# A change to a kernel

A Trainium2 kernel in Tile. Each change is traced through the code before it is run; then its result is given, and at the end why.

## The inputs

From the reference program:

~~~python
D_MODEL = 1024
BATCH = 1
SEQ = 1024
DEPTH = 2
N_A = DEPTH // 2
N_B = DEPTH - N_A
EXPAND = 2
A_WIDTH = EXPAND * D_MODEL
POOL_WINDOWS = (2, 4, 8, 16)
N_POOL_GROUPS = len(POOL_WINDOWS)
GROUP_WIDTH = A_WIDTH // N_POOL_GROUPS
HEAD_DIM = 64
N_HEADS = D_MODEL // HEAD_DIM
N_KV_HEADS = max(1, N_HEADS // 8)
GQA_GROUPS = N_HEADS // N_KV_HEADS
B_WIDTH = N_HEADS * HEAD_DIM
WINDOW = 128
BLOCK = 128
N_BUCKETS = 32
MAX_DISTANCE = 128
EPS = 1e-6
NEG_INF = -1e30
kernel_name = "yoco_pool_swa_sink_hybrid"
_drawn_inputs = setup_inputs
def setup_inputs(seed: int = 0) -> dict:
    key = jax.random.key(seed)
    ks = jax.random.split(key, 18)
    D, E, GW = D_MODEL, A_WIDTH, GROUP_WIDTH
    nrm = jax.random.normal
    f32 = jnp.float32
    return {
        "x": nrm(ks[0], (BATCH, SEQ, D), f32),
        "c": nrm(ks[1], (BATCH, D), f32),
        "norm_g": 1.0 + 0.05 * nrm(ks[2], (DEPTH, D), f32),
        "ada_w": 0.5 * D ** -0.5 * nrm(ks[3], (DEPTH, D, 3 * D), f32),
        "ada_b": 0.02 * nrm(ks[4], (DEPTH, 3 * D), f32),
        "a_w_in": D ** -0.5 * nrm(ks[5], (N_A, D, 2 * E), f32),
        "a_w_group": GW ** -0.5 * nrm(ks[6], (N_A, N_POOL_GROUPS, GW, GW), f32),
        "a_scale": 1.0 + 0.1 * nrm(ks[7], (N_A, E), f32),
        "a_w_out": E ** -0.5 * nrm(ks[8], (N_A, E, D), f32),
        "kv_norm_g": 1.0 + 0.05 * nrm(ks[9], (D,), f32),
        "kv_ada_w": 0.5 * D ** -0.5 * nrm(ks[10], (D, 2 * D), f32),
        "kv_ada_b": 0.02 * nrm(ks[11], (2 * D,), f32),
        "w_kv": D ** -0.5 * nrm(ks[12], (D, 2 * N_KV_HEADS * HEAD_DIM), f32),
        "b_w_in": D ** -0.5 * nrm(ks[13], (N_B, D, 2 * B_WIDTH), f32),
        "b_sinks": 0.5 * nrm(ks[14], (N_B, N_HEADS), f32),
        "b_w_out": B_WIDTH ** -0.5 * nrm(ks[15], (N_B, B_WIDTH, D), f32),
        "rel_bias": 0.5 * nrm(ks[16], (N_BUCKETS, N_HEADS), f32),
        "final_g": 1.0 + 0.05 * nrm(ks[17], (D,), f32),
    }
def setup_inputs(seed=0):
    import zlib
    import numpy as np
    out = dict(_drawn_inputs(seed))
    spreads = {}
    factors = {'norm_g': 3.9,
     'ada_b': 3.756,
     'a_scale': 2.896,
     'kv_norm_g': 8.0,
     'kv_ada_b': 8.0,
     'b_sinks': 64.0,
     'rel_bias': 3.267}
    for name, (base, spread) in spreads.items():
        noise = np.random.default_rng([zlib.crc32(name.encode()), seed]).standard_normal(out[name].shape)
        drawn = base * np.exp(spread * noise) if base else spread * noise
        out[name] = __import__('jax').numpy.asarray(drawn.astype(out[name].dtype))
    for name, factor in factors.items():
        out[name] = (out[name] * factor).astype(out[name].dtype)
    return out
~~~

## The kernel

This version passes the check below. Parts that the changes do not touch are left out, as marked.

~~~python
from contextlib import ExitStack
import numpy as np
import concourse.bacc as _bacc
import concourse.bass as bass
import concourse.tile as _tile
from concourse import mybir
from concourse.bass_utils import run_bass_kernel_spmd as _run
from concourse.masks import make_identity
from concourse._compat import with_exitstack
F32 = mybir.dt.float32
F32R = mybir.dt.float32r
AF = mybir.ActivationFunctionType
ALU = mybir.AluOpType
PSUM = bass.MemoryType.PSUM
P = 128
D = 1024
T = 1024
H = 512
KT = D // P
WINDOWS = (2, 4, 8, 16)
EPS = 1e-6
NEG = -1e30
PAD = 16
C_ADAB, C_NG, C_KVB, C_KVG, C_ASC, C_FG, C_SINK = 0, 48, 64, 80, 88, 104, 112
NPACK = 128
LAGS = (6.0, 6.0)
GAPS = (6.9, 6.9, 6.6, 6.6, 6.6, 6.6, 6.6, 6.6)
FIRST = 3.2
PREP = (2.6, 4.0, 2.5)
FINISH = (1.0, 0.5)
AFTER = (0.1, 0.8, 1.4)
STEP = (1.0, 1.75, 2.1)
LATE = 5
ADA = (0, 0, 0, 2, 4, 4, 4, 4, 4, 4, 1, 1, 1, 1, 0, 0)
STAGED = (0, 0, 0, 0, 0, 0, 1, 1, 2, 2, 1, 1, 1, 1, 1, 0)
ENDS = (0, 1, 3, 5, 7)
CONST_FILL = 44
SLOT_FILL = 32
@with_exitstack
def trunk(ctx, tc, xT, c, pack, ada_first, ada_rest, wu0_in, wg0_in, wa, wg, wao, wkv,
          wb, wbo, bias_in, outT):
    nc = tc.nc
    mm = nc.tensor.matmul
    cp = ctx.enter_context(tc.tile_pool(name="const", bufs=1))
    xp = ctx.enter_context(tc.tile_pool(name="xres", bufs=1))
    wp = ctx.enter_context(tc.tile_pool(name="wts", bufs=2))
    hp = ctx.enter_context(tc.tile_pool(name="hpool", bufs=8))
    sp = ctx.enter_context(tc.tile_pool(name="small", bufs=2))
    pp = ctx.enter_context(tc.tile_pool(name="psum", bufs=1, space=PSUM))
    kp = ctx.enter_context(tc.tile_pool(name="kept", bufs=1, space=bass.MemoryType.DRAM))
    BANKS = {"d": 4, "S": 2, "tp": 1, "o": 1}
    def bank(tag):
        return pp.tile([P, H], F32, tag=tag, name="ps_" + tag, bufs=BANKS[tag])
    pair_at = [1]
    def bank_pair():
        i = pair_at[0]
        pair_at[0] += 1
        return bank("d"), bank(("S", "tp", "S", "o")[i % 4])
    def half(q):
        return slice(q * H, (q + 1) * H)
    pk = cp.tile([P, NPACK], F32, name="pk")
    xt, xk = [], []
    def new_x():
        xt[:] = [xp.tile([P, 2, T], F32, tag="x", name="x", bufs=4) for _ in range(KT // 2)]
        xk[:] = [xt[k // 2][:, k % 2, :] for k in range(KT)]
    new_x()
    ident = cp.tile([P, P], F32, name="ident")
    make_identity(nc, ident)
    ones = cp.tile([P, 1], F32, name="ones")
    nc.vector.memset(ones, 1.0)
    invd = cp.tile([P, 1], F32, name="invd")
    nc.vector.memset(invd, 1.0 / D)
    mhalf = cp.tile([P, 8], F32, name="mhalf")
    nc.vector.memset(mhalf, -0.5)
    rcnt = cp.tile([P, 16], F32, name="rcnt")
    for i in range(16):
        nc.gpsimd.memset(rcnt[:, i:i + 1], float(np.float32(1.0) / np.float32(i + 1)))
    asch = cp.tile([P, 16], F32, name="asch")
    nsink = cp.tile([P, 16], F32, name="nsink")
    early = cp.tile([P, 1], F32, name="early")
    nc.scalar.activation(early, ones, AF.Exp)
    adac = cp.tile([P, 64], F32, name="adac")
    acol = cp.tile([P, 28], F32, name="acol")
    cp.tile([P, CONST_FILL], F32, name="fill")
    def split_w(raw):
        wh = wp.tile([P, 1024], F32R, tag="wh", name="wh")
        nc.scalar.copy(out=wh, in_=raw)
        wl = wp.tile([P, 1024], F32R, tag="wl", name="wl")
        nc.vector.tensor_sub(out=wl, in0=raw, in1=wh.bitcast(F32))
        return wh, wl
    def fetch(*srcs):
        r = []
        for src in srcs:
            r.append(wp.tile([P, 1024], F32, tag="raw", name="raw"))
            nc.sync.dma_start(r[-1], src)
        return r
    def load_w(src):
        return split_w(*fetch(src))
    kept_w, turns = {}, [0]
    def keep(key, hi, lo, queue=nc.sync):
        kept_w[key] = [kp.tile([P, 1024], F32, name="kw") for _ in range(2)]
        for dst, src in zip(kept_w[key], (hi, lo)):
            queue.dma_start(dst, src.bitcast(F32))
    def pair_tiles():
        tags = (("raw", "raw"), ("wh", "wl"), ("wh", "wl"))[turns[0] % 3]
        turns[0] += 1
        return [wp.tile([P, 1024], F32R, tag=t, name="w2") for t in tags]
    def rstd_stats(sq, n, more=None):
        st = bank("o")
        for i, t in enumerate((sq,) if more is None else (sq, more)):
            for j in range(n):
                mm(st[:, j:j + 1], t[:, j * P:(j + 1) * P], invd, start=i == 0 and j == 0,
                   stop=j == n - 1 and (i == 1 or more is None))
        v = sp.tile([P, 8], F32, tag="v", name="v")
        nc.vector.tensor_scalar_add(out=v[:, :n], in0=st[:, :n], scalar1=EPS)
        rs = sp.tile([P, 8], F32, tag="rs", name="rs")
        nc.gpsimd.tensor_tensor(out=rs[:, :n], in0=v[:, :n], in1=mhalf[:, :n], op=ALU.pow)
        return rs
    def rstd_spread(rs, n):
        bc = bank("tp")
        for j in range(n):
            mm(bc[:, j * P:(j + 1) * P], rs[:, j:j + 1].broadcast_to([P, P]), ident,
               start=True, stop=True)
        return bc
    sqh = [None, None]
    sq_t = {}
    def square_s(n, q):
        xs = xk[n][:, half(q)]
        if n == 0:
            sqh[q] = sp.tile([P, H], F32, tag="xn", name="sqh", bufs=5)
            nc.scalar.activation(sqh[q], xs, AF.Square)
        else:
            sq_t[n, q] = sp.tile([P, H], F32, tag="xn", name="sq", bufs=5)
            nc.scalar.activation(sq_t[n, q], xs, AF.Square)
    def square_a(n, q, add=None):
        if n:
            (add or nc.vector).tensor_add(out=sqh[q], in0=sqh[q], in1=sq_t.pop((n, q)))
    def square_add(n, q, add=None):
        square_s(n, q)
        square_a(n, q, add)
    def dense_mm(ps, w, off, acts, k, n):
        lh, ll = w[0][:, off + k * P:off + (k + 1) * P], w[1][:, off + k * P:off + (k + 1) * P]
        mm(ps, lh, acts(k, 0), start=k == 0, stop=False)
        mm(ps, lh, acts(k, 1), start=False, stop=False)
        mm(ps, ll, acts(k, 0), start=False, stop=k == n - 1)
    def passes(ps, w, off, acts, n, start=True, stop=True):
        for k in range(n):
            lh = w[0][:, off + k * P:off + (k + 1) * P]
            ll = w[1][:, off + k * P:off + (k + 1) * P]
            for s, (lhs, hl) in enumerate(((lh, 0), (lh, 1), (ll, 0))):
                for q, p in ps:
                    mm(p, lhs, acts(k, hl, q), start=start and k == 0 and s == 0,
                       stop=stop and k == n - 1 and s == 2)
    with ExitStack() as sa:
        ap = sa.enter_context(tc.tile_pool(name="apool", bufs=1))
        def tmp():
            return ap.tile([P, 2 * PAD + T], F32, tag="tmp", name="tmp", bufs=3)[:, :PAD + T]
        def unit(name, dtype=F32R, shape=(P, 2, 2, H)):
            return ap.tile(list(shape), dtype, tag="h", name=name, bufs=6)
        slots_at = []
        def slot(name):
            if not slots_at:
                slots_at.append(ap.tile([P, SLOT_FILL], F32, name="fill2"))
            return ap.tile([P, 2, H], F32R, tag="wo", name=name, bufs=4)
        dp = sa.enter_context(tc.tile_pool(name="dram", bufs=1, space=bass.MemoryType.DRAM))
        first_t = unit("first", F32, (P, 2, T))
        cact = ap.tile([P, T], F32, name="cact")
        nc.scalar.dma_start(cact[0:1, :], c)
        def ada_dot(raw, ca, col, bcol):
            nc.vector.tensor_tensor_reduce(
                out=raw, in0=raw, in1=ca, scale=0.5, scalar=pk[:, bcol:bcol + 1],
                op0=ALU.mult, op1=ALU.add, accum_out=adac[:, col:col + 1])
        rest_cols = ([(16 + i, C_ADAB + 16 + i) for i in range(8)]
                     + [(48 + i, C_KVB + i) for i in range(16)]
                     + [(24 + i, C_ADAB + 24 + i) for i in range(24)])
        rest_at = [0]
        def ada_step():
            if rest_at[0] < len(rest_cols):
                i = rest_at[0]
                raw = tmp()[:, :T]
                nc.sync.dma_start(raw, ada_rest[i])
                ada_dot(raw, cact, *rest_cols[i])
                rest_at[0] += 1
        def mod_scale(dst, sc, g, n=8):
            nc.vector.scalar_tensor_tensor(
                out=acol[:, dst:dst + n], in0=adac[:, sc:sc + n], scalar=1.0,
                in1=pk[:, g:g + n], op0=ALU.add, op1=ALU.mult)
        wgr = unit("wgr", F32, (P, 4, H))
        wgs = [hp.tile([P, 4, H], F32R, tag="h", name="wgs") for _ in range(2)]
        wus, w0 = [], [unit("w0") for _ in range(4)]
        second_t = ap.tile([P, 2, T], F32, tag="szu", name="second", bufs=1)
# ... lines 192 to 196 left out
        def fetch_c(ci, parts=(slice(0, T),)):
            nc.sync.dma_start(wgr[:, ci, :], wg0_in[ci])
            raws[ci] = wp.tile([P, 1024], F32, tag="raw", name="raw")
            for cols in parts:
                nc.sync.dma_start(raws[ci][:, cols], wu0_in[ci, :, cols])
        def fetch_x(q, ks):
            for k in ks:
                nc.sync.dma_start(xk[k][:, half(q)], xT[k * P:(k + 1) * P, half(q)])
        def fetch_ada(k):
            ads[k] = [wp.tile([P, T], F32, tag=t, name="ad") for t in ("wh", "wl")]
            for i in range(2):
                last = nc.sync.dma_start(ads[k][i], ada_first[k, :, i, :]).ins
            return last
        def split_wg(ci):
            nc.scalar.copy(out=wgs[0][:, ci, :], in_=wgr[:, ci, :])
            nc.gpsimd.tensor_sub(out=wgs[1][:, ci, :], in0=wgr[:, ci, :],
                                 in1=wgs[0][:, ci, :].bitcast(F32))
        def split_wu(ci, cols=slice(0, T)):
            if len(wus) <= ci:
                wus.append(hp.tile([P, 2, T], F32R, tag="h", name="wu"))
            w = wus[ci]
            nc.scalar.copy(out=w[:, 0, cols], in_=raws[ci][:, cols])
            nc.vector.tensor_sub(out=w[:, 1, cols], in0=raws[ci][:, cols],
                                 in1=w[:, 0, cols].bitcast(F32))
        def join_mm(m, ps, ci, passes=(0, 1, 2)):
            for s in passes:
                a, b = ((0, 0), (0, 1), (1, 0))[s]
                mm(ps, wus[ci][:, a, m * P:(m + 1) * P], wgs[b][:, ci, :],
                   start=ci == 0 and s == 0, stop=ci == 3 and s == 2)
        def joined_h(*ms):
            for m in ms:
                nc.scalar.copy(out=w0[m // 2][:, m % 2, 0, :], in_=jb[m])
        def joined_l(*ms):
            for m in ms:
                w = w0[m // 2][:, m % 2]
                nc.vector.tensor_sub(out=w[:, 1, :], in0=jb[m], in1=w[:, 0, :].bitcast(F32))
        def dots(k, i, gain=True):
            ada_dot(ads[k][i], cact, 8 * i + k, C_ADAB + 8 * i + k)
            if i and gain:
                gain_col(k)
        def gain_col(k):
            g = pk[:, C_NG + k:C_NG + k + 1]
            nc.scalar.activation(acol[:, k:k + 1], adac[:, 8 + k:9 + k], AF.Identity,
                                 bias=g, scale=g)
        blk, blk_k = {}, {}
        def block(k, q):
            c, i = k // 4, k % 4
            if (q, c) == (1, 0):
                if (k, q) not in blk_k:
                    t = slot("a21")
                    blk_k[k, q] = t[:, 0, :], t[:, 1, :]
            elif (k, q) not in blk_k:
                if (q, c, i // 2) not in blk:
                    blk[q, c, i // 2] = hp.tile([P, 2, 2, H], F32R, tag="h", name="ha")
                t = blk[q, c, i // 2]
                blk_k[k, q] = t[:, i % 2, 0, :], t[:, i % 2, 1, :]
            return blk_k[k, q]
        def first_parts(k, q):
            return (acol[:, k:k + 1], adac[:, k:k + 1], *block(k, q))
        def first_f(k, q):
            return xk[k][:, half(q)]
        def first_h(k, q):
            a, b, h, _ = first_parts(k, q)
            nc.vector.scalar_tensor_tensor(out=first_f(k, q), in0=first_f(k, q), scalar=a,
                                           in1=rbs[q], op0=ALU.mult, op1=ALU.mult)
            nc.scalar.activation(h, first_f(k, q), AF.Identity, bias=b, scale=1.0)
        def first_l(k, q):
            _, b, h, l = first_parts(k, q)
            nc.vector.scalar_tensor_tensor(out=l, in0=first_f(k, q), scalar=b,
                                           in1=h.bitcast(F32), op0=ALU.add, op1=ALU.subtract)
        psu = {}
        def first_mm(k, q, passes=(0, 1, 2)):
            if k == 0 and 0 in passes:
                for i in range(4):
                    psu[i, q] = bank(("d", ("tp", "o", "S", "S")[i])[q])
            order = [(s, i) for s in passes for i in range(4)]
            if (k, q) == (KT - 1, 1):
                order.sort(key=lambda e: e[1])
            for s, i in order:
                w, hl = ((0, 0), (1, 0), (0, 1))[s]
                mm(psu[i, q], w0[k // 2][:, k % 2, w, i * P:(i + 1) * P], block(k, q)[hl],
                   start=k == 0 and s == 0, stop=k == KT - 1 and s == 2)
        sq2 = [[t[:, 1, half(i)] for i in range(2)] for t in (first_t, second_t)]
        sqs = {}
        def squares(q, *ks):
            for n in ks:
                if n < 2:
                    sqs[n, q] = sq2[q][n]
                elif n % 2 == 0:
                    t = tmp()
                    sqs[n, q], sqs[n + 1, q] = t[:, half(0)], t[:, half(1)]
                nc.scalar.activation(sqs[n, q], xk[n][:, half(q)], AF.Square)
        def adds(q, *ks):
            for n in ks:
                s = sq2[q][n % 2]
                nc.vector.tensor_add(out=s, in0=s, in1=sqs[n, q])
        def fold(q):
            nc.vector.tensor_add(out=sq2[q][0], in0=sq2[q][0], in1=sq2[q][1])
            return sq2[q][0]
        ET = mybir.EngineType
        with tc.manual_schedule(engines={ET.PE, ET.Activation, ET.DVE, ET.Pool, ET.SP}):
            fetch_c(0, (half(0), half(1)))
            nc.sync.dma_start(pk, pack)
# ... lines 300 to 308 left out
            def warm(n):
                for _ in range(n):
                    mm(warm_bank[:, :P], ident, ident, start=True, stop=True)
            def join_all(ci, ms=range(6), s=(0, 1, 2)):
                for m in ms:
                    join_mm(m, jb[m], ci, s)
# ... lines 315 to 391 left out
            for k in (4, 1, 5, 2, 6, 3, 7):
                if k == 3:
                    first_raw = fetch(wa[16])
                if k != 4:
                    last_load = fetch_ada(k)
# ... lines 397 to 408 left out
        last = [next(i for i in reversed(traced) if i.engine == e)
                for e in (ET.Activation, ET.DVE, ET.Pool)] + [last_load]
        ring = [0]
        def next_bank():
            i = ring[0]
            ring[0] += 1
            return bank(("d", "tp", "d", "o", "d", "S", "d", "S")[i % 8])
        def gemm_full(w, off, acts, n):
            ps = next_bank(), next_bank()
            passes(list(enumerate(ps)), w, off, acts, n)
            return ps
        def shifted(name="u"):
            u = tmp()
            nc.gpsimd.memset(u[:, 0:PAD], 0.0)
            return u
        def pooled(g, u):
# ... lines 425 to 431 left out
            fix = ap.tile([P, 16], F32, tag="fix", name="fix", bufs=2)
# ... lines 433 to 442 left out
        def pool_split(g, ct, u):
            cur = pooled(g, u)
            p = pts[ct] = xp.tile([P, 2, T], F32R, tag="x", name="p", bufs=4)
            nc.scalar.copy(out=p[:, 0, :], in_=cur)
            nc.vector.tensor_sub(out=p[:, 1, :], in0=cur, in1=p[:, 0, :].bitcast(F32))
        sums_t = [[], [], [], []]
        def sum_part(i, j, hl):
            return sums_t[i][j // 2][:, j % 2, hl, :]
        def block_sums(j):
            if j % 2 == 0:
                for i in range(4):
                    sums_t[i].append(hp.tile([P, 2, 2, H], F32R, tag="h", name="hs") if i == 0
                                     else unit("hs"))
            f11, f21, f12, f22 = [first_f(4 * c + j, q) for c in range(2) for q in range(2)]
            b1, b2, bs = adac[:, j:j + 1], adac[:, 4 + j:5 + j], acol[:, 24 + j:25 + j]
# ... lines 458 to 462 left out
            for i, s, a, shift, b, op0, op1 in parts:
                if shift is None:
                    nc.vector.tensor_tensor(out=s, in0=a, in1=b, op=op1)
                else:
                    nc.vector.scalar_tensor_tensor(out=s, in0=a, scalar=shift, in1=b, op0=op0,
                                                   op1=op1)
# ... lines 469 to 472 left out
        def weight_blocks(raws):
            ws = [None] * 7
            def new(i):
                t = (wp.tile([P, 2, H], F32R, tag=("wh", "wl")[i in (1, 5)], name="ws")
                     if i in (0, 1, 4, 5) else slot("ws"))
                ws[i] = t
            for i in (0, 1, 2, 6, 3, 4, 5):
                new(i)
            full = lambda: sp.tile([P, H], F32, tag="xn", name="tw", bufs=5)
            b11, b21 = raws[0][:, half(0)], raws[0][:, half(1)]
            b12, b22 = raws[1][:, half(0)], raws[1][:, half(1)]
            def split(i, src):
                nc.scalar.copy(out=ws[i][:, 0, :], in_=src)
                nc.vector.tensor_sub(out=ws[i][:, 1, :], in0=src, in1=ws[i][:, 0, :].bitcast(F32))
            def diff(a, b):
                t = full()
                nc.vector.tensor_sub(out=t, in0=a, in1=b)
                return t
# ... lines 491 to 499 left out
            split(6, t4)
            return ws
        def product(ps, w, acts, start):
            for k in range(4):
                lh, ll = w[:, 0, k * P:(k + 1) * P], w[:, 1, k * P:(k + 1) * P]
                for s, (lhs, hl) in enumerate(((lh, 0), (lh, 1), (ll, 0))):
                    mm(ps, lhs, acts(k, hl), start=start and k == 0 and s == 0,
                       stop=k == 3 and s == 2, skip_group_check=True)
        def pair_products(ws, evac):
            b_acts = lambda q, c: lambda k, hl: block(4 * c + k, q)[hl]
            s_acts = lambda i: lambda k, hl: sum_part(i, k, hl)
            def seed(src):
                ps = next_bank()
                with tc.high_priority():
                    nc.scalar.copy(out=ps, in_=src)
                return ps
            a, e = next_bank(), next_bank()
            product(a, ws[0], b_acts(0, 0), True)
            b = seed(a)
            product(e, ws[1], s_acts(0), True)
            p5 = sp.tile([P, H], F32, tag="xn", name="p5", bufs=5)
            with tc.high_priority():
                nc.scalar.copy(out=p5, in_=e)
            product(a, ws[2], s_acts(1), False)
            c = seed(a)
            product(b, ws[3], b_acts(0, 1), False)
            evac(0, 0, b, None)
            product(a, ws[4], s_acts(2), False)
            d = seed(a)
            evac(1, 1, a, p5)
            product(c, ws[5], s_acts(3), False)
            evac(1, 0, c, p5)
            product(d, ws[6], b_acts(1, 1), False)
            evac(0, 1, d, None)
        def take_u(u, q, ps, more):
            dst = u[:, PAD + q * H:PAD + (q + 1) * H]
            if more is None:
                nc.scalar.copy(out=dst, in_=ps)
            else:
                nc.vector.tensor_add(out=dst, in0=ps, in1=more)
        def take_z(sz, q, ps, more):
            if more is not None:
                nc.vector.tensor_add(out=ps, in0=ps, in1=more)
            nc.scalar.activation(sz[:, half(q)], ps, AF.Tanh, scale=0.5)
            nc.vector.scalar_tensor_tensor(
                out=sz[:, half(q)], in0=sz[:, half(q)], scalar=1.0, in1=ps,
                op0=ALU.add, op1=ALU.mult)
        def residual(n, q, ps, col):
            xs = xk[n][:, half(q)]
            nc.vector.scalar_tensor_tensor(out=xs, in0=ps, scalar=adac[:, col + n:col + n + 1],
                                           in1=xs, op0=ALU.mult, op1=ALU.add)
        kept_g = [dp.tile([P, T], F32, name=f"kept_g{i}") for i in range(14)]
        kept_y = [dp.tile([P, T], F32, name=f"kept_y{i}") for i in range(4)]
        z_acts = lambda k, hl, q: block(k, q)[hl]
        def gated(i, ys, sz):
            gf = tmp()[:, :T] if ys[1] is None else ys[1]
            for q in range(2):
                nc.vector.scalar_tensor_tensor(
                    out=gf[:, half(q)], in0=ys[0][q], scalar=asch[:, i:i + 1],
                    in1=sz[:, half(q)], op0=ALU.mult, op1=ALU.mult)
            if i < 14:
                nc.sync.dma_start(kept_g[i], gf)
            return gf
        def sz_tile():
            return ap.tile([P, 2, T], F32, tag="szu", name="sz", bufs=1)
        def pool_first(i):
            u = shifted()
            for q in range(2):
                take_u(u, q, psu[i, q], None)
            nc.sync.dma_start(kept_y[i], pooled(0, u))
        gate_tiles = [None]
        def first_gate(d, w):
            ps = gemm_full(w, 0, z_acts, KT)
            if d % 2 == 0:
                gate_tiles[0] = sz_tile()
            sz = gate_tiles[0][:, d % 2, :]
            for q in range(2):
                take_z(sz, q, ps[q], None)
            y = tmp()[:, :T]
            nc.sync.dma_start(y, kept_y[d])
            gated(d, ([y[:, half(q)] for q in range(2)], y), sz)
        def plain_u(g, ct, w):
            ps = gemm_full(w, 0, z_acts, KT)
            u = shifted()
            for q in range(2):
                take_u(u, q, ps[q], None)
            pool_split(g, ct, u)
        def pair_w(kind, g, j):
            if kind == "Y":
                return load_w(wg[g, j])
            t = (16 if kind == "Z" else 0) + 4 * g + 2 * j
            return weight_blocks(fetch(wa[t], wa[t + 1]))
        steps = [("U", 1, 1)]
        for g in range(1, 4):
            if g > 1:
                steps += [("U", g, 0), ("U", g, 1)]
            steps += [("Z", g, 0), ("Y", g, 0), ("Z", g, 1), ("Y", g, 1)]
        with ExitStack() as after:
            for ins in last:
                after.enter_context(tc.issue_after(ins))
            with tc.manual_schedule(engines={ET.PE, ET.Activation, ET.DVE, ET.Pool}):
                w = split_w(*first_raw)
                pool_first(0)
                pool_first(1)
                for d in range(4):
                    nxt = load_w(wa[16 + d + 1] if d < 3 else wa[4])
                    if d in (1, 2):
                        pool_first(d + 1)
# ... lines 608 to 614 left out
        def split_g(k, raws):
            if k % 2 == 0:
                g_units[0] = hp.tile([P, 2, 2, H], F32R, tag="h", name="gh")
                if k < 12:
                    g_units[1] = unit("gh")
                elif k == 12:
                    g_units[1] = ap.tile([P, 2, 2, H], F32R, tag="szu", name="gh", bufs=1)
            for q in range(2):
                t = slot("gh") if q == 1 and k >= 14 else g_units[q][:, k % 2]
                g_parts[k, q] = t[:, 0, :], t[:, 1, :]
                nc.scalar.copy(out=t[:, 0, :], in_=raws[q])
                nc.vector.tensor_sub(out=t[:, 1, :], in0=raws[q], in1=t[:, 0, :].bitcast(F32))
        def gather(*ks):
            for k in ks:
                if k % 2 or k in (4, 6):
                    raws = [sp.tile([P, H], F32, tag="xn", name="gr", bufs=5) for _ in range(2)]
                    for q in range(2):
                        nc.sync.dma_start(raws[q], kept_g[k][:, half(q)])
                else:
                    raw = tmp()[:, :T]
                    nc.sync.dma_start(raw, kept_g[k])
                    raws = [raw[:, half(q)] for q in range(2)]
                split_g(k, raws)
        def again_x(*ks):
            for k in ks:
                for q in range(2):
                    nc.sync.dma_start(xk[k][:, half(q)], xT[k * P:(k + 1) * P, half(q)])
        with tc.manual_schedule(engines={ET.PE}):
            nxt = pair_w(*steps[0])
            for i, (kind, g, j) in enumerate(steps):
                w, nxt = nxt, pair_w(*steps[i + 1]) if i + 1 < len(steps) else None
                if kind == "U":
                    parts = []
                    pair_products(w, lambda *args: parts.append(args))
                    for t in (1, 0):
                        u = shifted()
                        for tt, q, ps, more in parts:
                            if tt == t:
                                take_u(u, q, ps, more)
                        pool_split(g, 2 * j + t, u)
                elif kind == "Z":
                    gate_tiles[0] = sz = sz_tile()
                    pair_products(w, lambda t, q, ps, more: take_z(sz[:, t, :], q, ps, more))
                    for _ in range(5 * j if g < 3 else 0):
                        ada_step()
                    if (g, j) == (3, 1):
                        gather(0, 1, 2, 3)
                else:
                    for t in range(2):
                        ps = gemm_full(w, t * 512, lambda k, hl, q: pts[k][:, hl, half(q)], 4)
                        gf = gated(4 * g + 2 * j + t, (ps, None), gate_tiles[0][:, t, :])
                        if (g, j) == (3, 1):
                            split_g(14 + t, [gf[:, half(q)] for q in range(2)])
                    for _ in range(2 if g < 3 else 0):
                        ada_step()
            def half_w(n, hf):
                return load_w(wao[n, hf])
            def g_acts(hf):
                return lambda k, hl, q: g_parts[8 * hf + k, q][hl]
            order = ([(0, 0), (1, 0), (0, 1), (1, 1)]
                     + [(n, hf) for n in range(2, KT) for hf in range(2)])
            ws, outs = {}, {}
            staged = [1, 8, 9, 2, 3, 10, 11, 4, 5, 12, 13]
            stage_hi = []
            def stage():
                i = staged.pop(0)
                raw = tmp()[:, :1024]
                nc.gpsimd.dma_start(raw, wb[i])
                hi = stage_hi[len(staged) % 2].rearrange("p a c -> p (a c)")
                nc.scalar.copy(out=hi, in_=raw)
                lo = raw.bitcast(F32R)
                nc.vector.tensor_sub(out=lo, in0=raw, in1=hi.bitcast(F32))
                keep(("b", i), hi, lo, nc.gpsimd)
            ws[0, 0] = half_w(0, 0)
            gather(4, 5, 6, 7)
            for i, (n, hf) in enumerate(order):
                if i + 1 < len(order):
                    ws[order[i + 1]] = half_w(*order[i + 1])
                if i == 0:
                    gather(8, 9)
                    new_x()
                    again_x(0)
                    gather(10, 11, 12, 13)
                elif i < 8:
                    again_x(i)
                qs = (0, 1) if n < LATE else (0,)
                if hf == 0:
                    outs[n] = [next_bank() for _ in qs]
                passes([(q, outs[n][q]) for q in qs], ws[n, hf], 0, g_acts(hf), KT,
                       hf == 0, hf == 1)
                for _ in range(ADA[i]):
                    ada_step()
                if STAGED[i] and not stage_hi:
                    stage_hi += [slot("stage") for _ in range(2)]
                for _ in range(STAGED[i]):
                    stage()
                if hf == 1:
                    for q in qs:
                        residual(n, q, outs[n][q], 16)
                    for q in qs:
                        square_add(n, q)
            assert rest_at[0] == len(rest_cols) and not staged
            mod_scale(8, 56, C_KVG)
            mod_scale(16, 32, C_NG + 8)
        late = list(range(LATE, KT))[::-1]
        def last_chunk(i):
            n, c = late[i // 4], i % 4
            if c == 0:
                got[n] = bank(("S", "d")[i // 4 % 2])
            passes([(1, got[n])], ws[n, c // 2], (c % 2) * 512,
                   lambda k, hl, q: g_parts[4 * c + k, q][hl], 4, c == 0, c == 3)
        class Modulated:
            def __init__(self, q, rb, a0, shift):
                self.q, self.rb, self.a0, self.shift, self.tiles = q, rb, a0, shift, []
                self.xn = {}
            def fold_h(self, k, f):
                if k % 2 == 0:
                    self.tiles.append(hp.tile([P, 2, 2, H], F32R, tag="h", name="hm"))
                a, b, h = self.args(k)
                self.xn[k] = f
                nc.vector.scalar_tensor_tensor(out=f, in0=xk[k][:, half(self.q)], scalar=a,
                                               in1=self.rb, op0=ALU.mult, op1=ALU.mult)
                nc.scalar.activation(h, f, AF.Identity, bias=b, scale=1.0)
            def fold_l(self, k):
                _, b, h = self.args(k)
                nc.vector.scalar_tensor_tensor(
                    out=self.tiles[k // 2][:, k % 2, 1, :], in0=self.xn.pop(k), scalar=b,
                    in1=h.bitcast(F32), op0=ALU.add, op1=ALU.subtract)
            def args(self, k):
                a, b = self.a0 + k, self.shift + k
                return acol[:, a:a + 1], adac[:, b:b + 1], self.tiles[k // 2][:, k % 2, 0, :]
            def __call__(self, k, i, q=0):
                return self.tiles[k // 2][:, k % 2, i, :]
        rb = slot("rb")[:, 0, :].bitcast(F32)
        hk0 = Modulated(0, rb, 8, 48)
        h10 = Modulated(0, rb, 16, 24)
        got = {}
        plan = []
        def at(t, f, *args):
            plan.append((t, len(plan), f, args))
        def put(k, f, *args):
            got[k] = f(*args)
        def step_h(m, k):
            if k % 2 == 0:
                got["xn"] = tmp()
            m.fold_h(k, got["xn"][:, half(k % 2)])
        def get_raw(key, src):
            lraw[key] = fetch(src)[0]
        def take_h(key):
            w = (ws if isinstance(key, tuple) else got)[key] = [
                wp.tile([P, 1024], F32R, tag=t, name=t) for t in ("wh", "wl")]
            nc.scalar.copy(out=w[0], in_=lraw[key])
        def take_l(key):
            w = (ws if isinstance(key, tuple) else got)[key]
            nc.vector.tensor_sub(out=w[1], in0=lraw.pop(key), in1=w[0].bitcast(F32))
            if key in again:
                keep(again[key], *w)
        lraw = {}
        again = {"wk": ("kv", 0), "wv": ("kv", 1), "wq": ("b", 0)}
        NT = 12 * 0.2157
        nl = 4 * len(late)
        weights = ([((n, hf), wao[n, hf]) for n in late[1:] for hf in range(2)]
                   + [("wk", wkv[0]), ("wv", wkv[1]), ("wq", wb[0])])
        for i, (key, src) in enumerate(weights):
            t = NT * 2 * (i + 1)
            at(t - 4 * NT + 1.31 if i > 1 else -1.0, get_raw, key, src)
            at(t + 0.05, take_h, key)
            at(t + 1.3, take_l, key)
        for i in range(nl):
            at(NT * i, last_chunk, i)
            if i % 4 == 3:
                t, n = NT * (i + 1), late[i // 4]
                at(t + AFTER[0], lambda n: residual(n, 1, got[n], 16), n)
                at(t + AFTER[1], square_s, n, 1)
                at(t + AFTER[2], square_a, n, 1)
        at(NT - 0.01, lambda: put("st", rstd_stats, sqh[0], 4))
        at(2 * NT - 0.01, lambda: nc.scalar.copy(out=rb, in_=rstd_spread(got["st"], 4)))
        for i in range(16):
# ... lines 793 to 795 left out
            at(t + STEP[2], m.fold_l, i % 8)
        for j, w in enumerate(("wk", "wv")):
            for k in range(KT):
                def kv_mm(j, k, w):
                    if k == 0:
                        got["ps" + w] = bank("d")
                    dense_mm(got["ps" + w], got[w], 0, hk0, k, KT)
                at(NT * nl + NT * 2 * j + NT / 4 * k, kv_mm, j, k, w)
        with tc.manual_schedule(engines={ET.PE, ET.Activation, ET.DVE, ET.Pool}):
            for _, _, f, args in sorted(plan, key=lambda e: e[:2]):
                f(*args)
    bp = ctx.enter_context(tc.tile_pool(name="bpool", bufs=1))
    bias = bp.tile([P, 16, P], F32, name="bias")
    nc.scalar.dma_start(bias, bias_in)
    tri = bp.tile([P, 2, P], mybir.dt.int8, name="tri")
# ... lines 811 to 813 left out
    KH = [bp.tile([P, T], F32R, name=f"KH{i}") for i in range(2)]
    KL = [bp.tile([P, T], F32R, name=f"KL{i}") for i in range(2)]
    VS = bp.tile([P, 16, 2, 64], F32R, name="VS")
    KSTEP = 3 * 0.2133
    def gemm_steps(w, off, acts, n, done, cols=H):
        ps = bank("d")[:, :cols]
        for k in range(n):
            dense_mm(ps, w, off, acts, k, n)
            yield KSTEP * cols / H
        done(ps)
    def keys(q, hk, ps=None):
        def done(ps):
            cols = half(q)
            for kv in range(2):
                a, b = slice(kv * 64, kv * 64 + 64), slice((1 - kv) * 64, (1 - kv) * 64 + 64)
                nc.scalar.copy(out=KH[kv][a, cols], in_=ps[a, :])
                nc.scalar.copy(out=KH[kv][b, cols], in_=ps[a, :])
                hs = KH[kv][a, cols].bitcast(F32)
                nc.vector.tensor_sub(out=KL[kv][a, cols], in0=ps[a, :], in1=hs)
                nc.vector.tensor_sub(out=KL[kv][b, cols], in0=ps[a, :], in1=hs)
        if ps is not None:
            return done(ps)
        return ("kv", 0), lambda w: gemm_steps(w, 0, hk, KT, done)
    vts = {}
    def values(q, hk, ps=None):
        def done(ps):
            vts[q] = bp.tile([P, H], F32, tag="ol", name="vt", bufs=1)
            nc.scalar.copy(out=vts[q], in_=ps)
        if ps is not None:
            return done(ps)
        return ("kv", 1), lambda w: gemm_steps(w, 0, hk, KT, done)
    def values_split(q):
        def run(w):
            ps = bank("d")
            for j in range(4):
                nc.tensor.transpose(ps[:, j * P:(j + 1) * P], vts[q][:, j * P:(j + 1) * P], ident)
            pv = ps.rearrange("p (s c) -> p s c", c=64)
            vh, vl = VS[:, q * 8:q * 8 + 8, 0, :], VS[:, q * 8:q * 8 + 8, 1, :]
            nc.scalar.copy(out=vh, in_=pv)
            nc.vector.tensor_sub(out=vl, in0=pv, in1=vh.bitcast(F32))
            yield 0.43
        return None, run
    qts, szs = {}, {}
    def queries(q, r, j, h1):
        def run(w):
            if j == 0:
                pool, tag, bufs = (bp, "q2", 2) if r < 2 else (hp, "h", 8)
                qts[q, r] = pool.tile([P, 2, 2, H], F32R, tag=tag, name="qt", bufs=bufs)
            qt = qts[q, r]
            def done(ps):
                for e in range(2):
                    a, b = slice(e * 64, e * 64 + 64), slice((1 - e) * 64, (1 - e) * 64 + 64)
                    nc.scalar.activation(qt[a, j, e, :], ps[a, :], AF.Copy, scale=0.125)
                    nc.vector.scalar_tensor_tensor(
                        out=qt[b, j, e, :], in0=ps[a, :], scalar=0.125,
                        in1=qt[a, j, e, :].bitcast(F32), op0=ALU.mult, op1=ALU.subtract)
            yield from gemm_steps(w, 0, h1, KT, done)
        return ("b", 2 * r + j), run
    def gates(q, r, j, h1):
        def run(w):
            if j == 0:
                szs[q, r, "tile"] = bp.tile([P, 2, H], F32, tag="szb", name="szb", bufs=2)
            sz = szs[q, r, "tile"]
            def done(ps):
                nc.scalar.activation(sz[:, j, :], ps, AF.Tanh, scale=0.5)
                nc.vector.scalar_tensor_tensor(out=sz[:, j, :], in0=sz[:, j, :], scalar=1.0,
                                               in1=ps, op0=ALU.add, op1=ALU.mult)
                if j == 1:
                    szs[q, r] = sz
            yield from gemm_steps(w, 0, h1, KT, done)
        return ("b", 8 + 2 * r + j), run
    done_blocks = set()
    def attend(q, r, b):
# ... lines 887 to 889 left out
        pt = bp.tile([P, 4, P + 8], F32, tag="P", name="pt", bufs=2)
        nc.gpsimd.tensor_copy(out=pt[:, :, P:P + 1],
                              in_=nsink[:, 4 * r:4 * r + 4].unsqueeze(2))
        nm = sp.tile([P, 4], F32, tag="nm", name="nm")
        den = sp.tile([P, 4], F32, tag="den", name="den")
        for j in range(2):
            s = bank("S").rearrange("p (e c) -> p e c", e=2)
            lo = 0 if b else P
            if b == 0:
                nc.vector.memset(s[:, :, :P], NEG)
# ... lines 900 to 924 left out
        cur = bp.tile([P, 2, H], F32R, tag="ph", name="cur", bufs=2)
# ... lines 926 to 928 left out
        if b:
            prev = bp.tile([P, 2, H], F32R, tag="pp", name="prev", bufs=1)
# ... lines 931 to 938 left out
        yield LAGS[1]
        while (q, r) not in szs:
            yield KSTEP
        sz = szs[q, r]
        o = bank("o")
        for x, (blk, ph) in enumerate(parts):
            v = VS[:, 2 * blk + kv].rearrange("p x c -> p (x c)")
            mm(o, v, ph[:, 0], start=x == 0, stop=False)
            mm(o, v, ph[:, 1], start=False, stop=x == len(parts) - 1)
        ol = bp.tile([P, H], F32, tag="ol", name="ol", bufs=1)
        nc.scalar.activation(ol[0:64, :], o[64:128, :], AF.Copy, scale=0.5)
        of = bp.tile([P, 2 * P], F32, tag="of", name="of", bufs=1)
# ... lines 951 to 955 left out
        of = of.rearrange("p (j c) -> p j c", c=P)
# ... lines 957 to 961 left out
    def out_part(q, part, n2):
        def run(w):
            acts = lambda k, i: qts[q, 2 * part + k // 2][:, k % 2, i, :]
            for i in range(2):
                n = 2 * n2 + i
                def done(ps):
                    residual(n, q, ps, 40)
                    if part == 1:
                        square_add(n, q, nc.gpsimd)
                yield from gemm_steps(w, i * 512, acts, 4, done)
        return ("o", part, n2), run
    def bare(f):
        def run(w):
            f()
            yield 0.1
        return None, run
    state = {}
    sqq = {}
    def out_quarter(c, n2):
        def run(w):
            acts = lambda k, i: qts[1, 2 + k // 2][:, k % 2, i, c * 256:(c + 1) * 256]
            for i in range(2):
                n = 2 * n2 + i
                xs = xk[n][:, H + c * 256:H + (c + 1) * 256]
                def done(ps):
# ... lines 987 to 989 left out
                    if n == 0:
                        sqq[c] = bp.tile([P, 2, 256], F32, tag="ol" if c else "rb1",
                                         name="sqq", bufs=1)
                    sq = sqq[c]
                    if n == 0:
                        nc.scalar.activation(sq[:, 0, :], xs, AF.Square)
                    else:
                        nc.scalar.activation(sq[:, 1, :], xs, AF.Square)
                        if n < KT - 1:
                            nc.vector.tensor_add(out=sq[:, 0, :], in0=sq[:, 0, :],
                                                 in1=sq[:, 1, :])
# ... lines 1001 to 1004 left out
    def load_any(key):
        stays = key[0] == "o" and key[1] == 1
        if stays:
            t = hp.tile([P, 2, T], F32R, tag="h", name="wo")
            w = t[:, 0, :], t[:, 1, :]
            last_w.append(w)
        else:
            w = pair_tiles()
        if key in kept_w:
            for dst, src in zip(w, kept_w[key]):
                nc.gpsimd.dma_start(dst, src)
        else:
            raw = bp.tile([P, 1024], F32, tag="raw1", name="raw1", bufs=2)
            nc.sync.dma_start(raw, (wb if key[0] == "b" else wbo)[key[1:]])
            nc.scalar.copy(out=w[0], in_=raw)
            nc.vector.tensor_sub(out=w[1], in0=raw, in1=w[0].bitcast(F32))
            if not stays:
                keep(key, *w)
        return w
    def stats_quarter(c):
        def f():
            state["rs"] = rstd_stats(sqq[c][:, 0, :], 2, sqq[c][:, 1, :])
        return bare(f)
    def finish(t0, n, gap):
        ts = slice(t0, t0 + n * P)
        def gen():
            bc = rstd_spread(state["rs"], n)[:, :n * P]
            if gap:
                rb = sp.tile([P, H], F32, tag="xn", name="rbf", bufs=5)
                nc.scalar.copy(out=rb[:, :n * P], in_=bc)
                bc = rb[:, :n * P]
            k0 = 0
            for k in range(KT):
                xs = xk[k][:, ts]
                if n == 4:
                    nc.vector.scalar_tensor_tensor(
                        out=xs, in0=xs, scalar=pk[:, C_FG + k:C_FG + k + 1], in1=bc,
                        op0=ALU.mult, op1=ALU.mult)
                else:
                    (nc.gpsimd if gap else nc.vector).tensor_mul(out=xs, in0=xs, in1=bc)
                if gap or k in ENDS:
                    rows = outT[k0 * P:(k + 1) * P, ts].rearrange("(a p) t -> p a t", p=P)
# ... lines 1047 to 1049 left out
        def f():
            if gap:
                push(clock[0], gen())
            else:
                for _ in gen():
                    pass
        return bare(f)
    def stats(q):
        def f():
            state["rs"] = rstd_stats(sqh[q], 4)
        return bare(f)
    def norm_second():
        state["rb"] = bp.tile([P, H], F32, tag="rb1", name="rb1", bufs=1)
        nc.scalar.copy(out=state["rb"], in_=rstd_spread(state["rs"], 4))
# ... lines 1064 to 1068 left out
    def push(t, gen):
        events.append((t, len(done_events), gen))
        done_events.append(0)
        events.sort(key=lambda e: e[:2])
    done_events = []
    def advance():
        t, _, gen = events.pop(0)
        lag = next(gen, None)
        if lag is not None:
            push(max(clock[0], t) + lag, gen)
    def start(q, r, gap):
        def f():
            t = max(clock[0] + FIRST, last_start[0] + gap)
            for b in range(4):
                push(t + gap * b, attend(q, r, 4 * q + b))
            last_start[0] = t + gap * 3
        return bare(f)
    def prepare(m, ks, gap):
        def gen():
            if m.rb is None:
                m.rb = state["rb"]
            for k in ks:
                m.fold_h(k, sp.tile([P, H], F32, tag="xn", name="xn", bufs=5))
                m.fold_l(k)
                yield gap
        return bare(lambda: push(clock[0], gen()))
    def ready(q, part):
        def f():
            need = {(q, r, 4 * q + b) for r in (2 * part, 2 * part + 1) for b in range(4)}
            while not need <= done_blocks:
                advance()
        return bare(f)
    def project(q, r, h1, gap, after_first=()):
        return [queries(q, r, 0, h1), *after_first, queries(q, r, 1, h1), start(q, r, gap),
                gates(q, r, 0, h1), gates(q, r, 1, h1)]
    def project_out(q, part):
        return [ready(q, part)] + [out_part(q, part, n2) for n2 in range(4)]
    keys(0, hk0, got["pswk"])
    values(0, hk0, got["pswv"])
    specs = [
# ... lines 1109 to 1124 left out
        project_out(1, 0)[4],
        ready(1, 1),
        *[out_quarter(0, n2) for n2 in range(4)],
        out_quarter(1, 0), stats_quarter(0), out_quarter(1, 1), finish(H, 2, FINISH[1]),
        out_quarter(1, 2), out_quarter(1, 3),
        stats_quarter(1), finish(H + 256, 2, 0),
    ]
    with tc.manual_schedule(engines={mybir.EngineType.PE}):
        srcs = [i for i, sp_ in enumerate(specs) if sp_[0] is not None]
        loaded = {srcs[0]: got["wq"], srcs[1]: load_any(specs[srcs[1]][0])}
        for i, (src, run) in enumerate(specs):
            if src is not None:
                nxt = srcs.index(i) + 2
                if nxt < len(srcs):
                    loaded[srcs[nxt]] = load_any(specs[srcs[nxt]][0])
            for cost in run(loaded.pop(i, None)):
                clock[0] += cost
                while events and events[0][0] <= clock[0]:
                    advance()
        while events:
            advance()
def t5_slot_buckets():
    n = (np.arange(128)[:, None] - np.arange(128)[None, :]) % 128
    large = 16 + (np.log(np.maximum(n, 1) / 16) / np.log(128 / 16) * 16).astype(np.int32)
    return np.where(n < 16, n, np.minimum(large, 31)).astype(np.int32)
def kernel(x, c, norm_g, ada_w, ada_b, a_w_in, a_w_group, a_scale, a_w_out,
# ... lines 1151 to 1155 left out
    def cols(v):
        return v.reshape(-1, P).T
    pack = ct(np.concatenate([
        cols(ada_b), cols(norm_g), cols(f(kv_ada_b)), cols(f(kv_norm_g)), cols(f(a_scale)),
        cols(f(final_g)), np.repeat(f(b_sinks).reshape(1, 16), P, axis=0)], axis=1))
    at0 = ada_w[0].T.reshape(3, KT, P, D)
    at1 = ada_w[1].T.reshape(24, P, D)
    kvt = f(kv_ada_w).T.reshape(16, P, D)
    w_in, w_g, w_o = f(a_w_in)[0], f(a_w_group)[0], f(a_w_out)[0]
    ntile = lambda w: w.reshape(w.shape[0] // P, P, w.shape[1] // P, P).transpose(2, 1, 0, 3)
    arrays = dict(
# ... lines 1167 to 1174 left out
        wg=ct(w_g.reshape(4, 4, P, 2, 2, P).transpose(0, 3, 2, 4, 1, 5)).reshape(4, 2, P, 1024),
        wao=ct(w_o.reshape(2, 8, P, 8, P).transpose(3, 0, 2, 1, 4)).reshape(8, 2, P, 1024),
        wkv=ct(ntile(f(w_kv))).reshape(2, P, 1024),
        wb=ct(ntile(f(b_w_in)[0])).reshape(16, P, 1024),
# ... lines 1179 to 1184 left out
    aps = [nc.dram_tensor(k, a.shape, mybir.dt.from_np(a.dtype), kind="ExternalInput").ap()
           for k, a in arrays.items()]
    out = nc.dram_tensor("out", (D, T), F32, kind="ExternalOutput").ap()
    with _tile.TileContext(nc) as tc:
        trunk(tc, *aps, out)
    if not nc.is_finalized():
        nc.finalize()
    r = _run(nc, [arrays], core_ids=[0])
    return ct(r.results[0]["out"].T).reshape(1, T, D)
~~~

## The check

Each version is built for the chip and then run in the instruction-level simulator with its race detector on. The run must end, and the outputs must be finite and agree with the reference within bounds. A version can fail by a data race, a semaphore race, a deadlock, NaN or inf, wrong values, a read of memory that it has not written, or a refusal by the build. The simulator fills memory that was never written with NaN and refuses most reads of bytes that still belong to an earlier tile. Tile gives a tile its slot at its first write; tiles of one tag take their slots in the order in which the code first writes them, while other ready work may be reordered; a deadlock over slots is found when the kernel is built.

## Change 1, to the kernel above

~~~diff
--- before.py
+++ after.py
@@ -32,7 +32,8 @@
 STEP = (1.0, 1.75, 2.1)
 LATE = 5
 ADA = (0, 0, 0, 2, 4, 4, 4, 4, 4, 4, 1, 1, 1, 1, 0, 0)
-STAGED = (0, 0, 0, 0, 0, 0, 1, 1, 2, 2, 1, 1, 1, 1, 1, 0)
+BESIDE = 6
+STAGED = (0, 0, 0, 0, 0, 0, 1, 2, 2, 1, 1, 1, 1, 1, 1, 0)
 ENDS = (0, 1, 3, 5, 7)
 CONST_FILL = 44
 SLOT_FILL = 32
@@ -675,44 +676,61 @@
                      + [(n, hf) for n in range(2, KT) for hf in range(2)])
             ws, outs = {}, {}
             staged = [1, 8, 9, 2, 3, 10, 11, 4, 5, 12, 13]
-            stage_hi = []
-            def stage():
+            def stage_load():
                 i = staged.pop(0)
                 raw = tmp()[:, :1024]
                 nc.gpsimd.dma_start(raw, wb[i])
-                hi = stage_hi[len(staged) % 2].rearrange("p a c -> p (a c)")
+                return i, raw, stage_hi[len(staged) % 2].rearrange("p a c -> p (a c)")
+            def stage_split(i, raw, hi):
                 nc.scalar.copy(out=hi, in_=raw)
                 lo = raw.bitcast(F32R)
                 nc.vector.tensor_sub(out=lo, in0=raw, in1=hi.bitcast(F32))
                 keep(("b", i), hi, lo, nc.gpsimd)
             ws[0, 0] = half_w(0, 0)
             gather(4, 5, 6, 7)
-            for i, (n, hf) in enumerate(order):
-                if i + 1 < len(order):
-                    ws[order[i + 1]] = half_w(*order[i + 1])
+            def out_half(i):
+                n, hf = order[i]
+                qs = (0, 1) if n < LATE else (0,)
+                if hf == 0:
+                    outs[n] = [next_bank() for _ in qs]
+                passes([(q, outs[n][q]) for q in qs], ws[n, hf], 0, g_acts(hf), KT,
+                       hf == 0, hf == 1)
+                if hf == 1:
+                    for q in qs:
+                        residual(n, q, outs[n][q], 16)
+                    for q in qs:
+                        square_add(n, q)
+            for i in range(BESIDE):
+                ws[order[i + 1]] = half_w(*order[i + 1])
                 if i == 0:
                     gather(8, 9)
                     new_x()
                     again_x(0)
                     gather(10, 11, 12, 13)
-                elif i < 8:
+                else:
                     again_x(i)
-                qs = (0, 1) if n < LATE else (0,)
-                if hf == 0:
-                    outs[n] = [next_bank() for _ in qs]
-                passes([(q, outs[n][q]) for q in qs], ws[n, hf], 0, g_acts(hf), KT,
-                       hf == 0, hf == 1)
                 for _ in range(ADA[i]):
                     ada_step()
-                if STAGED[i] and not stage_hi:
-                    stage_hi += [slot("stage") for _ in range(2)]
-                for _ in range(STAGED[i]):
-                    stage()
-                if hf == 1:
-                    for q in qs:
-                        residual(n, q, outs[n][q], 16)
-                    for q in qs:
-                        square_add(n, q)
+                out_half(i)
+        with tc.manual_schedule(engines={ET.PE, ET.Activation, ET.DVE, ET.Pool, ET.SP}):
+            stage_hi = [slot("stage") for _ in range(2)]
+            raw = fetch(wao[order[BESIDE + 1]])
+            loaded = []
+            for i in range(BESIDE, len(order)):
+                if i + 1 < len(order):
+                    ws[order[i + 1]] = split_w(*raw)
+                if i + 2 < len(order):
+                    raw = fetch(wao[order[i + 2]])
+                if i < KT:
+                    again_x(i)
+                for r in loaded:
+                    stage_split(*r)
+                for _ in range(ADA[i]):
+                    ada_step()
+                loaded = [stage_load() for _ in range(STAGED[i])]
+                out_half(i)
+            for r in loaded:
+                stage_split(*r)
             assert rest_at[0] == len(rest_cols) and not staged
             mod_scale(8, 56, C_KVG)
             mod_scale(16, 32, C_NG + 8)
~~~

### Trace

1. Hunks in order.
 - `BESIDE = 6` is new, and `STAGED` changes at indices 7 and 9.
 - `stage` splits into `stage_load` (a "tmp" tile, a Pool-queue DMA from `wb[i]`, the choice of a "wo" tile) and `stage_split` (ACT copy, DVE subtraction, two Pool DMAs to DRAM).
 - The loop body becomes `out_half` (PSUM ring banks, "wh"/"wl" weights, residual, squares).
 - Trips 0 to 5 stay under PE-only manual order, with `ada_step` now before the matmuls.
 - Trips 6 to 15 move into a block that also fixes ACT, DVE, Pool and SP order. Their "raw" fetch is one trip earlier and their stage split one trip later.
 - `stage_hi` is made at that block's start, and `mod_scale` moves inside it.

2. Counts. The old `STAGED` sums to 1+1+2+2+5 = 11. The new one has 1, 2, 2 at indices 6 to 8 and six ones at 9 to 14, also 11, with 16 entries. `staged` holds 11 names, so the last pop is at i=14. `ADA` sums to 2+24+4 = 30. The earlier steps give 5·2 for the Z steps with j=1 and 2·4 for the Y steps, 18 in all. 48 equals `len(rest_cols)` = 8+16+24, so the assert holds.

3. Weight indexing. `order` is (0,0),(1,0),(0,1),(1,1),(2,0),(2,1),(3,0),(3,1),…,(7,1). The first loop at i=5 loads `order[6]`=(3,0). The block's first fetch is `wao[order[7]]`, and a tuple index gives the same as `wao[3, 1]`. `fetch` returns a list of one, and `split_w(*raw)` takes one tile. Trip 6 splits 7 and fetches 8; trip 10 splits 11 and fetches 12; trip 13 splits 14 and fetches 15; trip 14 splits 15 and `i + 2 = 16` fetches nothing; trip 15 splits nothing. Each `ws[n, hf]` exists before its `out_half`.

4. Do the two "raw" slots suffice under fixed SP order? When raw 7 is fetched, raw 6 has both its readers in `half_w(order[6])`, earlier in the code. At trip 6, raw 7 is read by the split before raw 8 is fetched. One tile is live at each fetch, so a slot is always free or freed by earlier instructions.

5. "wh"/"wl", two slots each. The split of 7 at trip 6 comes after `out_half(5)`, while weight 6 awaits `out_half(6)`. Two are live. The split of 8 at trip 7 needs weight 6's slot, whose last readers are the matmuls of `out_half(6)`, already issued on PE and waiting on nothing from trip 7. ACT waits for PE there, with no return edge. At the end 14 and 15, the halves of n=7, stay live for `last_chunk`, where `take_h` for (6,0) comes at 2·NT+0.05, after chunks 0 and 1.

6. "tmp", three slots, is the tighter case, since a stage tile now lives across a trip boundary. Trip 6 makes four ada tiles and then loads one stage tile. Trip 7 runs `stage_split` on it before its four `ada_step` calls, then loads two. Trip 8 splits both, runs four ada steps, loads two. Could an ada DMA on SP wait for a slot held by an unsplit stage tile? No: `for r in loaded: stage_split(*r)` precedes the ada loop, and ada tiles are read by their dot at once. At the two loads no other stage tile is unfinished, so at most two are live at once. Pool order is keep, keep, then the new loads; each keep waits for DVE, which waits only for the load issued in the trip before. Trip 15 splits the tile loaded at 14, and the trailing loop is empty.

7. Which hi tile belongs to which load? After the pops `len(staged)` is 10 at trip 6 (index 0), then 9 and 8 at trip 7 (1, 0), then 7 and 6 at trip 8 (1, 0). The two splits of one trip use different tiles. The next write of the same hi follows the DMA reading it through a tracked write-after-read; both are whole-tile accesses known to the scheduler. The `hi` AP is taken at load time but unwritten until the split, and nothing reads it before `nc.scalar.copy(out=hi, in_=raw)`.

8. "wo", four slots. `split_g(14)` and `split_g(15)` hold two through `last_chunk`, and the two stage tiles take the others. The last weight-block slots are read by `product` calls before that. `slot("rb")` is first written by the later plan, after the last keep of a stage tile, so a release precedes it. The earlier Python call to `slot("stage")` moves no first write across another tag user.

9. x tiles. The first loop calls `again_x` for 0 to 5, and the second has `if i < KT` for 6 and 7. All eight are covered. Residual 2 is at trip 5 and residual 3 at trip 7, with x3 loaded at trip 3; residual 7 is at trip 15. The tile holding 6 and 7 first gets a write from SP at trip 6, after the three earlier x tiles. The `pts` tiles it may replace are last read in the Y(3,1) matmuls. The residual columns 16 to 23 are the first eight ada columns, finished in the earlier steps.

10. PSUM. `next_bank` calls keep their sequence: two per n up to 4, one for 5 to 7. Residual reads of a bank precede its next allocation in the code. The `start` and `stop` arguments `hf == 0, hf == 1` are unchanged. (0,·) and (1,·) interleave, but in separate banks, so no first-matmul clears the other group's bits.

11. Fixed queues. SP now issues fetch, `again_x` and ada loads in code order; Pool issues keeps and loads. Steps 4 to 10 show that code order is itself a feasible order for the tags they count, so on these the fixed orders close no cycle with PE's. The Trainium skill's DMA page says two DMAs on one engine are not ordered without the completion semaphore; the reads of `wb` data by ACT and of hi/lo by the keeps are ordinary tile dependencies, for which Tile makes the waits. The unfixed SP loads of the first loop write earlier tiles of the same tags, so within a tag the first writes keep their place.

12. Names and operands. `out_half` closes over `outs` and `ws`, and `stage_load` over `stage_hi`; `stage_hi` is bound before the first call. `loaded` and `raw` are rebound by later code only after use. No operand form is new, no tile grows, and `mod_scale` still follows all dots. The left-out lines of `block_sums`, `pooled`, `gen` and others are not needed by these steps.

13. Weighing: no fault was found. The riskiest new access is the stage tile in "tmp" kept across a trip while SP and Pool are in fixed order. It is closed by the `stage_split` loop standing before the ada loop. Some risk remains in how the free SP work of the first loop meets the fixed SP block. The version is expected to pass.

Verdict before the run: it passes the check (chance of passing: 88 in 100).

### Result

The version passed the check.

## Why change 1 passed

A near version deadlocked:

~~~text
DeadlockException: Deadlock detected!
Tile tmp_3941 (needed by I-3942, InstDMACopy from kernel.py::182) is waiting for a slot of tag 'tmp' (without tag= or offset=, a tile's tag is its name) of pool 'apool' (bufs=3); all of that tag's slots are held by tmp_3865, tmp_3937, tmp_3939.
If the tiles on a line above must be live at the same time, raise bufs= for their tag or give some of them another tag.
  line 1208, in kernel: with _tile.TileContext(nc) as tc:
~~~

From that version to this one:

~~~diff
--- before.py
+++ after.py
@@ -724,11 +724,9 @@
                 if i < KT:
                     again_x(i)
-                ready, loaded = loaded, []
-                for _ in range(STAGED[i]):
-                    loaded.append(stage_load())
+                for r in loaded:
+                    stage_split(*r)
                 for _ in range(ADA[i]):
                     ada_step()
-                for r in ready:
-                    stage_split(*r)
+                loaded = [stage_load() for _ in range(STAGED[i])]
                 out_half(i)
             for r in loaded:
~~~

The riskiest place is the "tmp" tag, which has three slots (`bufs=3`). A stage tile loaded in one trip is not split until the next, and `ada_step` draws from the same tag.

The near version loaded new stage tiles before splitting the old ones. At trip 7 that means one tile left from trip 6 plus `STAGED[7]` = 2 new ones, which fills all three slots. `ADA[7]` = 4 then asks for a fourth tile, while the split that would free one stood below it in an order fixed for ACT, DVE, Pool and SP.

The message fits this. `tmp_3865` is likely the old tile, `tmp_3937` and `tmp_3939` the two loads, and `tmp_3941`, needed by I-3942, likely the first ada tile.

In the passing version `for r in loaded: stage_split(*r)` comes first. The ada steps then come with no stage tile left unsplit, and `loaded = [stage_load() for _ in range(STAGED[i])]` follows, so at most two stage tiles are held between trips.

The deciding rule comes from the message and the stated Tile behaviour: a tile needs a free slot of its tag at its first write. Combined with the order fixed for each engine, the accesses that free a slot must not depend on, or stand on their engine behind, work that waits for that slot, unless another slot of the tag can come free.

The trace in hindsight. The forecast was right. Step 6 decided it: it counted the stage tiles against three "tmp" slots and named the split loop before the ada loop, the very lines that the near version had in another order. Recounted: `STAGED` 11 before and after, `ADA` 30, earlier ada steps 18, total 48; (6,0) taken at 2·NT+0.05; hi index 0, then 1 and 0, then 1 and 0. One clause of step 6 is false: not each keep waits for DVE. The first keep of a pair reads `hi`, which `nc.scalar.copy(out=hi, in_=raw)` writes, so it waits for ACT; only the keep of `lo` waits for the DVE subtraction, which itself also reads `hi` and so waits for ACT as well as for the load. The conclusion stands, because the ACT copy needs only the load of the trip before and work issued earlier in the code. The pass settles the doubt left in step 13, whether the free SP work of the first loop fits with the fixed SP block, as far as the build and the simulator go. Nothing was run on a chip.

To carry over. When a load is moved a trip ahead of its use under a manual schedule, count for each trip the tiles of its tag held across the boundary plus the new ones, in code order, and where they exceed the tag's slots check that the step releasing the old tiles does not depend on, or stand on its engine behind, work that waits for a slot of that tag.
